# Two-layer transformer trunk with pooling mixer, attention and squared-ReLU MLPs

A Trainium2 kernel in Tile, and a series of changes to it. Each change is traced through the code, then its result is given.

The kernel runs two layers on 512 tokens of width 1024: a windowed pooling mixer and an MLP, then causal attention over 16 heads and a second MLP. Weights and activations are split into a high and a low float32r part by ScalarE and VectorE, and TensorE adds products of these parts in PSUM banks drawn from one pool of eight. The down projection treats 28 of its 32 row blocks in five groups by a seven-product scheme, whose operands `left` and `right` prepare two products ahead. Many matrices are stored with the even columns of a block before the odd ones, and `woven`, `unwoven` and `halves` convert between that order and the natural one. Tile derives the semaphore waits between conflicting reads and writes from the order in which the code records them.

## The inputs

The reference program's inputs, by name, type and shape:

~~~text
x: float32 [1, 512, 1024]
pool_w: float32 [1, 4, 256, 256]
pool_scale: float32 [1, 1024]
w_q: float32 [1, 1024, 1024]
w_kv: float32 [1024, 2048]
kv_norm_g: float32 [1024]
w_o: float32 [1, 1024, 1024]
w_up: float32 [2, 1024, 4096]
w_down: float32 [2, 4096, 1024]
mix_pre_g: float32 [2, 1024]
mix_post_g: float32 [2, 1024]
mlp_pre_g: float32 [2, 1024]
mlp_post_g: float32 [2, 1024]
~~~

## The kernel

This version passes the check below. Parts that the changes do not touch are left out, as marked.

~~~python
from contextlib import ExitStack, nullcontext
from functools import partial
import numpy as np
import concourse.bass as bass
import concourse.tile as tile
from concourse import mybir
from concourse._compat import with_exitstack
F32 = mybir.dt.float32
F32R = mybir.dt.float32r
ACT = mybir.ActivationFunctionType
ALU = mybir.AluOpType
P = 128
D = 1024
S = 512
T = S // P
KC = D // P
FF = 4096
NJ = FF // P
GRP = 4
GROUPS = (2, 3, 3, 3, 3)
MOST = max(GROUPS)
LOADS = {2: (0, 0), 3: (0, 1), 4: (1, 1), 5: (1, 0)}, {2: (0,), 4: (1,)}
HEADS = 16
HD = 64
PAIRS = HEADS // 2
WINDOWS = (2, 4, 8, 16)
EPS = 1e-6
TINY = 1e-24
TS = [slice(t * P, (t + 1) * P) for t in range(T)]
NS = [slice(0, 512), slice(512, 1024)]
def halves(x, n=1):
    return x.rearrange("p (h a b) -> p h a b", h=n, a=2)
def unwoven(x, n=1):
    return x.rearrange("p (h b a) -> p h a b", h=n, a=2)
def woven(x, c, n=S):
    at = c.start // n * n
    return x[:, at : at + n].rearrange("p (a b) -> p b a", a=2)[:, (c.start - at) // 2 : (c.stop - at) // 2]
SEG = {3: (0, 512), 2: (512, 384), 1: (896, 256), 0: (1152, 128)}
NSEG = 1280
MIX_ORDER = [
# ... lines 41 to 47 left out
ATT_ORDER = [
# ... lines 49 to 52 left out
SPLIT_ORDER = """o2 o3 o4 o5 o6 o7 v00 v01 k0 q0 v02 k1 q1 v03 k2 q2 v20 k3 q3 v21 k4 q4 v30 k5 q5 v31
    k6 q6 k7 q7""".split()
END_ORDER = [
# ... lines 56 to 64 left out
def last_steps(text):
    return [(w[0], [int(c) for c in w[1:]]) for w in text.split()]
MLP_ORDER = [
# ... lines 68 to 78 left out
def trunk(ctx, tc, x, bands, grow, pw, wup, wdn, wq, wk, wv, wo, out):
    nc = tc.nc
    pool = lambda name, bufs=1, **kw: ctx.enter_context(tc.tile_pool(name=name, bufs=bufs, **kw))
    keep = pool("keep")
    work = pool("work")
    wts = pool("wts")
    psum = pool("psum", 8, space=bass.MemoryType.PSUM)
    dram = pool("dram", space=bass.MemoryType.DRAM)
    uid = [0]
    def name(s):
        uid[0] += 1
        return f"{s}{uid[0]}"
    def ps():
        return psum.tile([P, 512], F32, tag="ps", name=name("ps"))
    xt = [keep.tile([P, D], F32, tag=f"x{t}", name=f"x{t}") for t in range(T)]
    eye = keep.tile([P, P + 4 * KC], F32, tag="eye", name="eye")
    ident, gc = eye[:, :P], eye[:, P:]
    nc.sync.dma_start(xt[0], x[TS[0], :])
    mhalf = keep.tile([P, 1], F32, tag="mhalf", name="mhalf")
    nc.vector.memset(mhalf, -0.5)
    xn3 = work.tile([P, 3, D], F32, tag="xn3", name="xn3")
    turn = [0]
    def xn_tile():
        turn[0] += 1
        return xn3[:, turn[0] % 3]
    def spare_tile():
        return work.tile([P, D], F32, tag="spare", name=name("spare"))
    rows = []
    def gain_row(r, t=None):
        t = work.tile([P, D], F32, tag="grow", name=name("grow")) if t is None else t
        rows.append(nc.sync.dma_start(t, grow[r : r + 1, :].broadcast_to((P, D))))
        return t
    behind, latest = {}, {}
    def weight(src, tiles, scaled=None, raw=None):
        if raw is None:
            raw = wts.tile([P, D], F32, tag="raw", bufs=2, name=name("raw"))
        nc.sync.dma_start(raw, src)
        def later(engine):
            return tc.issue_after(behind[engine].ins) if engine in behind else nullcontext()
        if scaled is not None:
# ... lines 119 to 127 left out
        def scaled(raw):
            m = max(n, 4)
            for k in range(m):
                c, at = raw[:, k * D // m : (k + 1) * D // m], lo + k * n // m
                nc.scalar.mul(c, c, gc[:, at : at + 1])
        return scaled
    gate, queue, made, ahead, dn_pool, att_pool, dn_raw = [False], [], {}, 4, [None], [None], {}
    def want(key, src, scaled=None):
        queue.append((key, src, scaled))
    def place(k):
        if k[0] == "dn":
            return dn_pool[0].pop(0)
        if k == ("o", 6):
            both = att_pool[0].tile([P, 2, D], F32R, tag="v", bufs=2, name=name("w"))
        else:
            count[0] += 1
            fourth = k[0] in "vkqo" and count[0] % 4 == 0 or k[0] == "up" and k[2] == 1
            both = wts.tile([P, 2, D], F32R, tag="wx" if fourth else "w", bufs=1 if fourth else 3, name=name("w"))
        return [both[:, 0], both[:, 1]]
    apart, kept, going = [], {}, []
    def split_apart(mp):
        if going and going[0] is not None and going[0][1] == 3:
            k, _, raw, hi, _ = going.pop(0)
            kept[k] = dram.tile([2, P, D], F32, tag=f"kept{len(kept)}", name=name("kept"))
            for n, t in enumerate((hi.bitcast(F32), raw)):
                latest["sp"] = nc.sync.dma_start(kept[k][n], t)
        if apart:
            k, src, scaled = apart.pop(0)
            n = len(apart) % 5
            if n < 3:
                raw = mp.tile([P, D], F32, tag="apart", bufs=3, name=name("apart"))
            else:
                raw = spare_tile() if n == 3 else work.tile([P, D], F32, tag="grow", name=name("apart"))
# ... lines 161 to 174 left out
    def make():
        k, src, scaled = queue.pop(0)
        if k in kept:
            made[k] = place(k)
            for n, t in enumerate(made[k]):
                latest["sp"] = nc.sync.dma_start(t.bitcast(F32), kept[k][n])
            return
        made[k] = weight(src, place(k), scaled, dn_raw.pop(k, None))
    def fill(n=1):
        if gate[0]:
            behind.update(latest)
        for _ in range(n):
            if queue and len(made) < ahead and (queue[0][0][0] != "dn" or dn_pool[0]):
                make()
    def get(key):
        while key not in made:
            make()
        return made.pop(key)
    for l in range(2):
        if l == 1:
# ... lines 195 to 211 left out
            asked = {x[0]: x for x in queue[n:]}
            for what in SPLIT_ORDER:
                key = (what[0], *(int(c) for c in what[1:]))
                apart.append(asked.pop(key))
            assert sorted(asked) == [("o", 0), ("o", 1)]
            queue[n - GRP : n + GRP] = queue[n : n + GRP - 1] + queue[n - GRP : n] + queue[n + GRP - 1 : n + GRP]
        for j in range(NJ):
            want(("up", l, j), wup[l, j])
        for j in range(NJ - GRP, NJ):
            want(("dn", l, j), wdn[l, j * P * D : (j + 1) * P * D].rearrange("(p d) -> p d", p=P))
    def split(src, hi, lo):
        latest["act"] = nc.scalar.copy(hi, src)
        latest["dve"] = nc.vector.tensor_tensor(out=lo, in0=src, in1=hi.bitcast(F32), op=ALU.subtract)
    def square_sum(src, junk, st, col):
        latest["act"] = nc.scalar.activation(junk, src, ACT.Square, scale=D**-0.5, accum_out=st[:, col : col + 1])
    def total(st, col, eps, op=ALU.add, engine=None):
        (engine or nc.gpsimd).tensor_scalar(
            out=st[:, col + 2 : col + 3], in0=st[:, col : col + 1], scalar1=st[:, col + 1 : col + 2],
            scalar2=eps, op0=ALU.add, op1=op,
        )
    def power(st, col):
        r = st[:, col + 3 : col + 4]
        latest["pool"] = nc.gpsimd.tensor_tensor(out=r, in0=st[:, col + 2 : col + 3], in1=mhalf, op=ALU.pow)
        return r
    def mm3(dst, ah, al, bh, bl, start, stop):
        nc.tensor.matmul(dst, ah, bh, start=start, stop=False)
        nc.tensor.matmul(dst, ah, bl, start=False, stop=False)
        nc.tensor.matmul(dst, al, bh, start=False, stop=stop)
    xnh = keep.tile([P, KC, S], F32R, tag="xnh", name="xnh")
    xnl = keep.tile([P, KC, S], F32R, tag="xnl", name="xnl")
    mlp_eps, normed_by, early = {}, {}, []
    class Update:
        def __init__(self, t, gpost, scaled, eps=EPS, gpre=None, final=False, xn=None, gcol=None):
            self.t, self.gpost, self.scaled, self.eps = t, gpost, scaled, eps
            self.gpre, self.gcol, self.final = gpre, gcol, final
            self.xn = xn_tile() if xn is None else xn
            self.st = keep.tile([P, 8], F32, tag=f"stat{t}", bufs=4, name=name("stat"))
            self.summed, self.held = False, {}
            self.cuts = NS
            if final and t == T - 1:
                self.cuts, self.scaled = [NS[0], slice(512, 768), slice(768, 1024)], xn_tile()
        def squares_of(self, n, y):
            square_sum(y, self.xn[:, self.cuts[n]], self.st, (0, 1, 4)[n])
            if n == 1 and len(self.cuts) > 2:
                total(self.st, 0, self.eps)
        def product(self, n, y, within=False):
            cut = self.cuts[n]
            if within:
                self.held[n] = y
            out = y if within else self.scaled[:, cut]
            return nc.vector.tensor_tensor(out=out, in0=y, in1=self.gpost[:, cut], op=ALU.mult)
        def first_total(self, engine=None):
            total(self.st, 0, self.eps, engine=engine)
            self.summed = True
# ... lines 266 to 280 left out
        def add_apart(self, n):
            x, cut = xt[self.t], self.cuts[n]
            part = self.scaled[:, cut]
            nc.scalar.mul(part, self.held.pop(n), self.r)
            nc.gpsimd.tensor_tensor(out=x[:, cut], in0=part, in1=x[:, cut], op=ALU.add)
        def squares_of_x(self, n):
            cut = self.cuts[n]
            square_sum(xt[self.t][:, cut], self.xn[:, cut], self.st, 4 + n)
        def second_total(self, engine=None):
            if self.gpre is None and self.gcol is None:
                total(self.st, 4, EPS, engine=engine)
# ... lines 292 to 294 left out
        def rstd(self):
            normed_by[self.t] = self
            if not self.summed:
                self.second_total()
            self.r = power(self.st, 4)
        def homogeneous_eps(self):
            m, q, r = self.st[:, 6:7], self.st[:, 0:1], self.r
            e = mlp_eps[self.t] = keep.tile([P, 1], F32, tag=f"eps{self.t}", bufs=2, name=name("eps"))
# ... lines 303 to 313 left out
        def transposes(self, h):
# ... lines 315 to 318 left out
            return pt
        def parts(self, h, pt):
            ks = slice(4 * h, 4 * h + 4)
            return pt.rearrange("p (k c) -> p k c", k=4), xnh[:, ks, TS[self.t]], xnl[:, ks, TS[self.t]]
        def high(self, h, pt):
            v, hi, lo = self.parts(h, pt)
            if self.gcol is None:
                latest["act"] = nc.scalar.copy(hi, v)
                return
            for c in range(4):
                k = self.gcol + 4 * h + c
                latest["act"] = nc.scalar.mul(hi[:, c], v[:, c], gc[:, k : k + 1])
        def low(self, h, pt):
            v, hi, lo = self.parts(h, pt)
            if self.gcol is None:
                latest["dve"] = nc.vector.tensor_tensor(out=lo, in0=v, in1=hi.bitcast(F32), op=ALU.subtract)
                return
            for c in range(4):
                k = self.gcol + 4 * h + c
                latest["dve"] = nc.vector.scalar_tensor_tensor(
                    out=lo[:, c], in0=v[:, c], scalar=gc[:, k : k + 1], in1=hi[:, c].bitcast(F32),
                    op0=ALU.mult, op1=ALU.subtract,
                )
        def transpose(self):
            for h in range(2):
                pt = self.transposes(h)
                self.high(h, pt)
                self.low(h, pt)
    pending = {}
    def need(*tiles):
        for t in tiles:
            if t in pending:
                pending.pop(t).transpose()
    def contract(lhs, w, y, first, tiles):
        last = len(lhs) - 1
        for t in tiles:
# ... lines 355 to 364 left out
    def finish(l, lhs, w, y, update):
        ups = [update(t, y[t]) for t in range(T)]
        bank, sums = {}, {}
        def within(t):
            return l == 1 and t >= T - 2
# ... lines 370 to 378 left out
        def evacuate(t, n):
            part = y[t][:, ups[t].cuts[n]]
            src = bank.pop((t, n))
            total = sums[t, n] = src if within(t) else part
            nc.vector.tensor_tensor(out=total, in0=src, in1=part, op=ALU.add)
        def add(t, n, apart=False):
            (ups[t].add_apart if apart else ups[t].add_part)(n)
            if l == 1 and (t, n) != (T - 1, 1):
                cut = NS[1] if t == T - 1 and n == 2 else ups[t].cuts[n]
                nc.sync.dma_start(out[TS[t], cut], xt[t][:, cut])
        def transposes(t, h):
            bank["t", t, h] = ups[t].transposes(h)
# ... lines 391 to 405 left out
    def y_tiles():
        return [work.tile([P, D], F32, tag=f"y{t}", name=name(f"y{t}")) for t in range(T)]
    class Seven:
        PRODUCTS = (
            (0, "r11", "w11", 0, 0), (1, "s3", "t3", 1, 1), (0, "s2", "t2", 1, 0), (1, "r22", "t4", 1, 0),
            (0, "s1", "t1", 1, 1), (2, "r12", "w21", 0, 0), (0, "s4", "w22", 0, 1),
        )
        def __init__(self, l, first, n, mp):
            self.l, self.first, self.n, self.mp = l, first, n, mp
            self.banks, self.written, self.operands = {}, None, {}
        def load(self, second, half=None):
            n = self.n
            if second:
                self.w2 = xn3.rearrange("p n d -> p (n d)").rearrange("p (h n c) -> p h n c", h=2, n=MOST)
            elif not half:
                self.w1 = self.mp.tile([P, 2, MOST, 512], F32, tag="w1", name=name("w1"))
            w, size = self.w2 if second else self.w1, P * n * 512
            src = wdn[self.l, self.first * P * D + 2 * second * size :][: 2 * size]
            src = src.rearrange("(h p n c) -> p h n c", h=2, p=P, n=n)
            halves = slice(0, 2) if half is None else slice(half, half + 1)
            nc.sync.dma_start(w[:, halves, :n], src[:, halves])
        def squares(self):
            self.r = self.mp.tile([P, 2, MOST, S], F32, tag="r", bufs=2, name=name("r"))
        def part(self, b):
            return self.r[:, b % 2, b // 2]
        def left(self, i):
            n, key = self.n, self.PRODUCTS[i][1]
            lo, hi = slice(0, S // 2), slice(S // 2, S)
            r11, r21, r12, r22 = (self.r[:, k, :n, h] for k in range(2) for h in (lo, hi))
            if i == 0:
                self.s1 = self.mp.tile([P, MOST, S // 2], F32, tag="s1", name=name("s1"))
            s1 = self.s1[:, :n]
            sub = lambda out, x, y, op=ALU.subtract: nc.vector.tensor_tensor(out=out, in0=x, in1=y, op=op)
            if key == "s3":
                sub(s1, r21, r22, ALU.add)
                sub(r21, r11, r21)
                sub(r11, s1, r11)
            elif key == "r22":
                sub(r11, r12, r11)
            src = {"r11": r11, "s3": r21, "s2": r11, "r22": r22, "s1": s1, "r12": r12, "s4": r11}[key]
            a = self.mp.tile([P, 2, MOST, S // 2], F32R, tag="a", bufs=2, name=name("a"))
            split(src, a[:, 0, :n], a[:, 1, :n])
            return a
        def right(self, i):
            n, key = self.n, self.PRODUCTS[i][2]
            w11, w12, w21, w22 = (w[:, h, :n] for w in (self.w1, self.w2) for h in range(2))
            if i == 0:
                self.e = self.mp.tile([P, MOST, 512], F32, tag="e", name=name("e"))
            e = self.e[:, :n]
            combine = lambda out, x, y, op=ALU.subtract: nc.vector.tensor_tensor(out=out, in0=x, in1=y, op=op)
            if key == "t3":
                combine(e, w22, w12)
            elif key == "t2":
                combine(e, e, w11, ALU.add)
            elif key == "t4":
                combine(e, w21, e)
            elif key == "t1":
                combine(w12, w12, w11)
            src = {"w11": w11, "t3": e, "t2": e, "t4": e, "t1": w12, "w21": w21, "w22": w22}[key]
            w = self.mp.tile([P, 2, MOST, 512], F32R, tag="w", bufs=2, name=name("w"))
            split(src, w[:, 0, :n], w[:, 1, :n])
            return w
        def make(self, i):
            self.operands[i] = self.left(i), self.right(i)
        def product(self, i, y, first):
            a, w = self.operands.pop(i)
            at, _, _, tokens, half = self.PRODUCTS[i]
# ... lines 473 to 488 left out
    def mlp(l, mp, update):
# ... lines 490 to 497 left out
        def up(j, pu=None):
            if pu is None:
                pu = ps()
                up_block(pu, get(("up", l, j)), slice(0, S))
                n = 1
            else:
                n = 2
            if j < plain:
                g = max(g for g, f in enumerate(firsts) if f <= j)
                r = groups[g].part(j - firsts[g])
            else:
                r = mp.tile([P, S], F32, tag="rp", name=name("rp"))
            nc.scalar.activation(halves(r, n), unwoven(pu, n), ACT.Relu)
            nc.scalar.activation(r, r, ACT.Square)
            if j >= plain:
                if j < plain + 3:
                    if j == plain:
                        squares.append(mp.tile([P, 3, 2, S], F32R, tag="r", bufs=2, name=name("sq")))
                    a = squares[0][:, j - plain]
                else:
                    a = work.tile([P, 2, S], F32R, tag="spare", name=name("sq"))
                split(r, a[:, 0], a[:, 1])
                squares.append((a[:, 0], a[:, 1]))
# ... lines 521 to 523 left out
        if l == 0:
            apart_hi[0] = wts.tile([P, 2, D], F32R, tag="wx", name=name("wx"))
# ... lines 526 to 544 left out
        for g, group in enumerate(groups):
# ... lines 546 to 556 left out
            for i in range(7):
                group.product(i, y, written if g == 0 else None)
                if 7 * g + i in steps:
                    with tc.issue_after(latest["act"].ins), tc.issue_after(latest["dve"].ins):
                        split_apart(mp)
                if ups:
                    up(ups.pop(0))
                if i + 2 < 7:
                    group.make(i + 2)
                elif coming:
                    coming.make(i + 2 - 7)
                elif i == 5:
                    piece = lambda tag, k, bufs=1: mp.tile([P, k, D], F32R, tag=tag, bufs=bufs, name=name("dn"))
                    w, e, x = piece("w1", 3), piece("e", 1), piece("w", 3, 2)
                    c = piece("apart", 1, 3)[:, 0]
                    dn_raw["dn", l, NJ - 2] = mp.tile([P, D], F32, tag="apart", bufs=3, name=name("dn"))
                    dn_raw["dn", l, NJ - 1] = mp.tile([P, D], F32, tag="apart", bufs=3, name=name("dn"))
                    dn_pool[0] = [[w[:, 0], w[:, 1]], [w[:, 2], e[:, 0]], [c, x[:, 2]], [x[:, 0], x[:, 1]]]
                if coming and i in LOADS[l]:
                    coming.load(*LOADS[l][i])
                if l == 0:
                    behind.update(latest)
                fill(1 + (coming is None and i == 6))
        assert not apart and not going
        gpost = gain_row((R_MLP_POST0, R_MLP_POST1)[l])
        count[0] = GRP - 1
        w = [get(("dn", l, j)) for j in range(plain, NJ)]
        dn_pool[0] = None
        fill(ahead)
        finish(l, squares[1:], w, y, lambda t, y: update(t, y, gpost))
    def up_block(pu, w, cols, last=False, ks=range(KC)):
        wh = w[0].rearrange("p (k c) -> p k c", k=KC)
        wl = w[1].rearrange("p (k c) -> p k c", k=KC)
        def moving(x, k):
            return woven(x[:, k], cols, cols.stop - cols.start)
        def low(k):
            nc.tensor.matmul(pu[:, cols], wl[:, k, :], moving(xnh, k), start=False, stop=k == KC - 1)
        for k in ks:
# ... lines 595 to 598 left out
        if last:
            for k in range(KC):
                low(k)
    with tc.tile_pool(name="mix0", bufs=1, reuse_waits="tile") as mp:
        warm = mp.tile([P, 512], mybir.dt.bfloat16, tag="warm", name="warm")
        nc.gpsimd.memset(warm, 0.0)
        BW = P + max(WINDOWS)
        NW, REACH = len(WINDOWS), max(WINDOWS)
        half = NW * BW // 2
        packed = mp.tile([P, half + NW * REACH], F32, tag="band", name="band")
        with tc.manual_schedule(engines={mybir.EngineType.Activation}):
            nc.scalar.dma_start(packed, bands)
            nc.scalar.preload_act_table_set("sigmoid_and_others")
        later = packed[:, :half].bitcast(mybir.dt.bfloat16).rearrange("p (w c) -> p w c", w=NW)
        first = packed[:, half:].rearrange("p (w c) -> p w c", w=NW)
        row = mp.tile([P, D], F32, tag="row", name="row")
        nc.vector.memset(row[:, NS[0]], 0.0)
        nc.gpsimd.memset(row[:, NS[1]], 0.0)
        ones = mp.tile([P, P], F32, tag="ones", name="ones")
        nc.gpsimd.memset(ones, 1.0)
        at = D + P + 4 * KC
        wpool = [mp.tile([P, n], F32, tag=f"pw{i}", name=f"pw{i}") for i, n in enumerate((at, D))]
        nc.scalar.dma_start(row[:1], grow[R_SCALE : R_SCALE + 1, :])
        with tc.manual_schedule(engines={mybir.EngineType.SP}):
            nc.sync.dma_start(xt[1], x[TS[1], :])
            nc.sync.dma_start(wpool[0], pw[:, :at])
            nc.sync.dma_start(xt[2], x[TS[2], :])
            nc.sync.dma_start(wpool[1], pw[:, at:])
            nc.sync.dma_start(xt[3], x[TS[3], :])
            gpost = gain_row(R_MIX_POST0)
            gpre0 = gain_row(R_MLP_PRE0, spare_tile())
        scale = mp.tile([P, D], F32, tag="scale", name="scale")
        junk = mp.tile([P, D], F32, tag="junk", name="junk")
        pwarm = ps()
        left, stats, ups, ys, own = {}, {}, {}, {}, {}
        BLOCKS = [range(0, 3), range(3, 6), range(6, 8)]
        def busy(n):
            for _ in range(n):
                nc.tensor.matmul(pwarm, warm[:, :P], warm, start=True, stop=True)
        def scale_row(n):
            left["r", n] = ps()
            nc.tensor.matmul(left["r", n], ones, row[:, NS[n]], start=True, stop=True)
        def scale_copy(n):
            nc.scalar.copy(scale[:, NS[n]], left.pop(("r", n)))
        def linear(i):
            for b in range(4):
                k, g = C_MIX_PRE0 * KC + 4 * i + b, 2 * i + b // 2
                w = wpool[i][:, b * 256 : (b + 1) * 256]
                nc.vector.scalar_tensor_tensor(
                    out=w, in0=w, scalar=wpool[0][:, D + P + k : D + P + k + 1],
                    in1=scale[:, g * 256 : (g + 1) * 256],
                    op0=ALU.mult, op1=ALU.mult,
                )
        def first_squares(t, n=None):
            if t not in stats:
                stats[t] = keep.tile([P, 8], F32, tag=f"stat{t}", bufs=4, name=name("stat"))
            if n is None:
                nc.vector.memset(stats[t][:, 1:2], 0.0)
                square_sum(xt[t], junk, stats[t], 0)
            elif n == 1:
                src = xt[t][:, NS[n]]
                nc.vector.tensor_tensor_reduce(
                    out=junk[:, NS[n]], in0=src, in1=src, scale=1.0 / D, scalar=0.0, op0=ALU.mult, op1=ALU.add,
                    accum_out=stats[t][:, 1:2],
                )
            else:
                square_sum(xt[t][:, NS[n]], junk[:, NS[n]], stats[t], n)
        def first_norm(t):
            total(stats[t], 0, EPS, engine=nc.vector if t < 2 else None)
            left["v", t] = power(stats[t], 0)
        def own_band(t):
            own[t] = mp.tile([P, NW, BW], F32, tag=f"own{t}", name=f"own{t}")
            r = left.pop(("v", t))
            if t:
                for g in (slice(NW // 2, NW), slice(0, NW // 2)):
                    nc.vector.tensor_scalar(out=own[t][:, g], in0=later[:, g], scalar1=r, scalar2=None, op0=ALU.mult)
                return
            for dst, src in ((own[t][:, :, REACH:], later[:, :, REACH:]), (own[t][:, :, :REACH], first)):
                g = slice(NW // 2, NW)
                nc.vector.tensor_scalar(out=dst[:, g], in0=src[:, g], scalar1=r, scalar2=None, op0=ALU.mult)
                g = slice(0, NW // 2)
                nc.scalar.mul(dst[:, g], src[:, g], r)
        def pooled(t, i):
            left["p", t, i] = ps()
            for c, cb in enumerate(BLOCKS[i]):
                g = cb // 2
                nc.tensor.matmul(
                    left["p", t, i][:, c * BW : (c + 1) * BW], xt[t][:, cb * P : (cb + 1) * P],
                    own[t][:, g], start=True, stop=True,
                )
        def copied(t, i):
            if t not in ys:
                ys[t] = mp.tile([P, KC, BW], F32, tag=f"y{t}", name=f"y{t}")
# ... lines 692 to 696 left out
        def reached(t, h):
            b = slice(4 * h, 4 * h + 4)
            first = ys[t][:, b, : max(WINDOWS)]
            nc.vector.tensor_tensor(out=first, in0=first, in1=ys[t - 1][:, b, P:], op=ALU.add)
        def mixed(t, h):
            if t not in ups:
                xn = mp.tile([P, D], F32, tag="xn", name="xn") if t == T - 1 else None
                ups[t] = Update(t, gpost, mp.tile([P, D], F32, tag=f"m{t}", name=f"m{t}"), gpre=gpre0, xn=xn)
# ... lines 705 to 710 left out
        def transposes(t, h):
            left["t", t, h] = ups[t].transposes(h)
        def load_up(j):
            k, src, _ = queue.pop(0)
            assert k == ("up", 0, j)
            if j < 2:
                raw = wts.tile([P, D], F32, tag="raw", bufs=2, name=name("raw"))
            else:
                raw = mp.tile([P, D], F32, tag=f"raw{j}", name=name("raw"))
            nc.sync.dma_start(raw, src)
            left["L", j] = raw, place(k)
        def high_up(j):
            raw, (hi, lo) = left["L", j]
            latest["act"] = nc.scalar.copy(hi, raw)
        def low_up(j):
            raw, (hi, lo) = left["L", j]
            latest["dve"] = nc.vector.tensor_tensor(out=lo, in0=raw, in1=hi.bitcast(F32), op=ALU.subtract)
        def half_up(j):
            early.append((ps(), left.pop(("L", j))[1]))
            up_block(*early[j], slice(0, S // 2))
# ... lines 731 to 751 left out
    with tc.tile_pool(name="mlp0", bufs=1, reuse_waits="tile") as mp:
        mlp(0, mp, lambda t, y, gpost: Update(t, gpost, y, mlp_eps[t]))
    with tc.tile_pool(name="att", bufs=1, reuse_waits="tile") as ap:
        att_pool[0] = ap
        def value_tile(u):
            return ap.tile([P, T, 4, 2, HD], F32R, tag="v", bufs=2, name=name("v"))
        def value_parts(v, s, src):
            pv4 = src.rearrange("p (h d) -> p h d", h=4)
            nc.scalar.copy(v[:, s, :, 0, :], pv4)
            nc.vector.tensor_tensor(
                out=v[:, s, :, 1, :], in0=pv4, in1=v[:, s, :, 0, :].bitcast(F32), op=ALU.subtract
            )
        half_w, half_bank = [], {}
        def half_values(i, part):
# ... lines 766 to 769 left out
            for s in part:
                if i == 0:
                    half_bank[s] = ps()
                for k in range(4 * i, 4 * i + 4):
                    (wh, wl), c = half_w[k // 2], NS[k % 2]
                    mm3(
                        half_bank[s], xnh[:, k, TS[s]], xnl[:, k, TS[s]], woven(wh, c), woven(wl, c), k == 0, k == KC - 1
                    )
                if i == 1:
                    for u in range(2):
                        value_parts(vs[u][1], s, half_bank[s][:, u * 256 : u * 256 + 256])
            if i == 1 and T - 1 in part:
                fill(ahead)
        def values(u, part):
            if u not in vs:
                vs[u] = [get(("v", u, h)) for h in range(2)], value_tile(u)
            w, v = vs[u]
            for s in part:
                pv = ps()
                for k in range(KC):
                    c = slice((k % 4) * 256, (k % 4) * 256 + 256)
                    mm3(
                        pv[:, :256], xnh[:, k, TS[s]], xnl[:, k, TS[s]],
                        woven(w[k // 4][0], c, 256), woven(w[k // 4][1], c, 256), k == 0, k == KC - 1,
                    )
                value_parts(v, s, pv[:, :256])
        started = {}
        def start(key, n):
            started[key] = ps(), get(key), n
            up_block(*started[key][:2], slice(0, S), ks=range(n))
        def project(key):
            if key in started:
                pq, w, n = started.pop(key)
                up_block(pq, w, slice(0, S), ks=range(n, KC))
            else:
                pq = ps()
                up_block(pq, get(key), slice(0, S))
            return pq
        def qk_tile(tag):
            return ap.tile([P, S], F32R, tag=tag, name=name(tag))
        half = [slice(0, HD), slice(HD, P)]
        def queries_keys(p, which="kq"):
            for what in which:
                src = project((what, p))
                hi, lo = qk_tile(f"{what}h"), qk_tile(f"{what}l")
                if what == "q":
                    src, high, low = unwoven(src), halves(hi), halves(lo)
                else:
                    src = src.rearrange("p (c d a) -> p d a c", d=2, a=2)
                    high, low = (x.rearrange("p (d a c) -> p d a c", d=2, a=2) for x in (hi, lo))
                latest["act"] = nc.scalar.copy(high, src)
                latest["dve"] = nc.vector.tensor_tensor(out=low, in0=src, in1=high.bitcast(F32), op=ALU.subtract)
                qk.setdefault(p, []).append((hi, lo))
                fill()
        begin = ap.tile([P, NSEG], mybir.dt.bfloat16, tag="begin", name="begin")
        us = [ap.tile([P, NSEG + 1], F32, tag=f"u{a}", name=f"u{a}") for a in range(2)]
        with tc.issue_after(latest["pool"].ins):
            nc.gpsimd.memset(begin, 0.0)
            for lo, n in SEG.values():
# ... lines 829 to 837 left out
        class Head:
            SCORES = (((3,), 0), ((2,), 512), ((1, 0), 896))
            TURNS = ((0,), (1, 3), (2,))
            def __init__(self, qk, p, a):
                self.qk, self.p, self.a, self.u = qk, p, a, us[a]
                self.pz, self.pt, self.parts, self.to = {}, {}, {}, {}
# ... lines 844 to 852 left out
            def for_(self, b):
                if b not in self.to:
                    if not self.to:
                        self.w = ap.tile([P, NSEG], F32, tag="w", bufs=2, name=name("w"))
# ... lines 857 to 860 left out
            def scan(self):
                self.e = ap.tile([P, NSEG], F32, tag="e", name=name("e"))
# ... lines 863 to 866 left out
            def weigh(self):
                nc.vector.tensor_tensor(out=self.w, in0=self.w, in1=self.e, op=ALU.mult)
            def turn(self, b):
# ... lines 870 to 872 left out
                hi, lo = (
                    ap.tile([P, n], F32R, tag=f"{x}{n}", bufs=4 if n == S else 2, name=name(x)) for x in ("ah", "al")
                )
                for s in self.TURNS[b]:
                    self.parts[s] = hi, lo, c
                    for i in range(s, T):
                        at = SEG[i][0] + s * P
                        nc.tensor.transpose(pt[:, c : c + P], self.w[:, at : at + P], ident)
                        c += P
                self.pt[b] = pt[:, :n], hi, lo
            def high(self, b):
                src, hi, lo = self.pt[b]
                latest["act"] = nc.scalar.copy(halves(hi), unwoven(src))
            def low(self, b):
                src, hi, lo = self.pt[b]
                latest["dve"] = nc.vector.tensor_tensor(
                    out=halves(lo), in0=unwoven(src), in1=halves(hi).bitcast(F32), op=ALU.subtract
                )
            def products(self, v):
                po = self.po = ps()
                for s in range(T):
                    c = self.parts[s][2]
                    for n in range(2):
                        nc.tensor.matmul(
                            po[:, s * P :], v[:, s, (2 * self.p + self.a) % 4].rearrange("p a d -> p (a d)"),
                            woven(self.parts[s][n], slice(c, c + S - s * P), self.parts[s][n].shape[1]),
                            start=n == 0 and s == 0, stop=n == 1 and s == T - 1,
                        )
            def out_low(self, o):
                nc.scalar.copy(o[half[self.a], :], self.po[half[1], :])
            def out(self, o):
                own = half[self.a]
                nc.vector.tensor_tensor(out=o[own, :], in0=self.po[half[0], :], in1=o[own, :], op=ALU.add)
        def scores(hs, b):
            (kh, kl), (qh, ql) = hs[0].qk
            for x in hs:
                x.pz[b] = ps()
            o = 0
            for i in Head.SCORES[b][0]:
                n = SEG[i][1]
                for m, (x, y) in enumerate(((qh, kh), (qh, kl), (ql, kh))):
                    for h in hs:
                        own = half[h.a]
                        nc.tensor.matmul(
                            h.pz[b][:, o : o + n], x[own, TS[i]], woven(y[own], slice(0, n)), start=m == 0, stop=m == 2,
                        )
                o += n
        def weights(p):
            hs = [Head(qk[p], p, a) for a in range(2)]
            for b in range(3):
                scores(hs, b)
            with tc.manual_schedule(engines={mybir.EngineType.Activation}):
                for x in hs:
                    for b in range(3):
                        x.against(b)
                    for b in range(3):
                        x.for_(b)
                    x.scan()
                    x.weigh()
            return hs
# ... lines 933 to 938 left out
        def pair_tile(p):
            if p < PAIRS - 1:
                both = ap.tile([P, D], F32R, tag="ohl", bufs=5, name=name("ohl"))
            else:
                both = ap.tile([P, NSEG], F32R, tag="e", name=name("ohl"))[:, :D]
            return both[:, NS[0]], both[:, NS[1]]
        def o_tile():
            return ap.tile([P, S], F32, tag="o", name=name("o"))
# ... lines 947 to 955 left out
        def out_proj(u, tiles):
            if u not in wos:
                wos[u] = [get(("o", 2 * u + c)) for c in range(2)]
            contract([os[2 * u + c] for c in range(2)], wos[u], y, u == 0, tiles)
        def end():
# ... lines 961 to 963 left out
            bank, o, ups, up = {}, {}, {}, {}
            def projected(t, n, pairs, first, stop):
                if first:
                    bank[t, n] = ps()
# ... lines 968 to 974 left out
            def added(t, n):
                part = y[t][:, NS[n]]
                nc.vector.tensor_tensor(out=part, in0=bank.pop((t, n)), in1=part, op=ALU.add)
            def update(t):
                if t not in ups:
                    ups[t] = Update(t, gpost1, y[t], gcol=C_MLP_PRE1 * KC)
                return ups[t]
            def products(q, a):
                heads[q][a].products(vs[q // 2][1])
            def out_low(q, a):
                if q not in o:
                    o[q] = o_tile() if q == p else us[0][:, :S]
                heads[q][a].out_low(o[q])
            def high(q):
                os[q] = pair_tile(q)
                latest["act"] = nc.scalar.copy(os[q][0], o[q])
            def low(q):
                latest["dve"] = nc.vector.tensor_tensor(
                    out=os[q][1], in0=o[q], in1=os[q][0].bitcast(F32), op=ALU.subtract
                )
            def transposes(t, h):
                bank["t", t, h] = ups[t].transposes(h)
            def taken(*key):
                return queue.pop([k for k, _, _ in queue].index(key))
            def load_out(c, parts):
# ... lines 1000 to 1002 left out
                for n in parts:
                    if c == 7:
                        w[c][n] = ap.tile([P, NSEG], F32R, tag="w", bufs=2, name=name("w"))[:, :D]
                    nc.sync.dma_start(w[c][n].bitcast(F32), kept["o", c][n])
            def load_up(j):
                src = taken("up", 1, j)[1]
                up[j] = wts.tile([P, D], F32, tag="raw", bufs=2, name=name("raw"))
                nc.sync.dma_start(up[j], src)
            def high_up(j):
                up[j] = up[j], place(("up", 1, j))
                latest["act"] = nc.scalar.copy(up[j][1][0], up[j][0])
            def low_up(j):
                raw, (hi, lo) = up[j]
                latest["dve"] = nc.vector.tensor_tensor(out=lo, in0=raw, in1=hi.bitcast(F32), op=ALU.subtract)
            def half_up(j):
                early.append((ps(), up[j][1]))
                up_block(*early[j], slice(0, S // 2), j == 2)
# ... lines 1020 to 1045 left out
        def until(key):
            while key not in made:
                make()
        qk, heads, gpost1 = {}, {}, None
        def step(what, i, part):
            nonlocal gpost1
            if what == "H":
# ... lines 1053 to 1081 left out
    with tc.tile_pool(name="mlp1", bufs=1, reuse_waits="tile") as mp:
        mlp(1, mp, lambda t, y, gpost: Update(t, gpost, y, mlp_eps[t], final=True))
def pooling_bands():
# ... lines 1085 to 1087 left out
    for w in WINDOWS:
        inside = ((s <= t) & (s > t - w)).astype(np.float32)
        before = ((s - P > t - w).astype(np.float32) / np.float32(w))[:, : max(WINDOWS)]
        first.append((inside / np.minimum(t + 1, w).astype(np.float32) - eye)[:, : max(WINDOWS)])
        later.extend((inside / np.float32(w) - eye, before))
    bits = np.ascontiguousarray(np.concatenate(later, axis=1)).view(np.uint32)
    assert not (bits & 0xFFFF).any()
    packed = np.ascontiguousarray((bits >> 16).astype(np.uint16)).view(np.float32)
    return np.concatenate([packed, *first], axis=1).astype(np.float32)
def grouped(w):
    w, parts, at = w.reshape(2, NJ, P, 2, 512), [], 0
    for n in GROUPS:
        own = w[:, at : at + 2 * n].reshape(2, n, 2, P, 2, 512)
        parts.append(own.transpose(0, 2, 4, 3, 1, 5).reshape(2, -1))
        at += 2 * n
    return np.concatenate([*parts, w[:, at:].reshape(2, -1)], 1)
def kernel(x, pool_w, pool_scale, w_q, w_kv, kv_norm_g, w_o, w_up, w_down,
           mix_pre_g, mix_post_g, mlp_pre_g, mlp_post_g):
    import concourse.bacc as bacc
    from concourse.bass_utils import run_bass_kernel_spmd
    a = {k: np.asarray(v) for k, v in locals().items() if not k.startswith(("bacc", "run"))}
    col = lambda g: g.reshape(KC, P).T
    blocks = lambda w, n: w.reshape(KC, P, -1, n).transpose(2, 1, 0, 3)
    apart = lambda w, n=S: w.reshape(*w.shape[:-1], -1, n // 2, 2).swapaxes(-1, -2).reshape(w.shape)
    wv = np.concatenate([
        blocks(w, n).reshape(-1, P, c, D).transpose(0, 2, 1, 3).reshape(4, P, D)
        for w, n, c in ((apart(a["w_kv"][:, D : D + 512]), 512, 4), (apart(a["w_kv"][:, D + 512 :], 256), 256, 2))
    ])
    pw = a["pool_w"][0].reshape(2, 4, P, 256).transpose(0, 2, 1, 3).reshape(2, P, D)
    gains = np.concatenate([
        col(a["mix_pre_g"][0]), col(a["kv_norm_g"]), col(a["mix_pre_g"][1]), col(a["mlp_pre_g"][1])
    ], 1)
    arrays = {
        "x": a["x"][0],
        "bands": pooling_bands(),
        "grow": np.stack([
            a["pool_scale"][0], a["mix_post_g"][0], a["mlp_pre_g"][0], a["mlp_post_g"][0],
            a["mix_post_g"][1], a["mlp_post_g"][1],
        ]),
        "pw": np.concatenate([pw[0], np.eye(P, dtype=np.float32), gains, pw[1]], 1),
        "wup": np.stack([blocks(w, P).reshape(NJ, P, D) for w in a["w_up"]]),
        "wdn": grouped(apart(a["w_down"])),
        "wq": blocks(a["w_q"][0], P).reshape(PAIRS, P, D),
        "wk": blocks(a["w_kv"][:, :D], P).reshape(PAIRS, P, D),
        "wv": wv,
        "wo": apart(a["w_o"][0]).reshape(PAIRS, P, D),
    }
    nc = bacc.Bacc("TRN2", target_bir_lowering=False, num_devices=1, dynamic_dma_scratch_size=256)
    given, args = {}, []
    for key, v in arrays.items():
        v = np.ascontiguousarray(v)
        given[f"in_{key}"] = v
        args.append(nc.dram_tensor(f"in_{key}", v.shape, mybir.dt.from_np(v.dtype), kind="ExternalInput").ap())
    args.append(nc.dram_tensor("out_0", (S, D), F32, kind="ExternalOutput").ap())
    with tile.TileContext(nc, schedule_with_timeline_sim=True) as tc:
        trunk(tc, *args)
    r = run_bass_kernel_spmd(nc, [given], core_ids=[0])
    return np.asarray(r.results[0]["out_0"]).reshape(1, S, D)
~~~

## The check

Each version is built for the chip and then run in the instruction-level simulator with its race detector on. The run must end, and the outputs must be finite and agree with the reference within bounds. A version can fail by a data race (a PSUM bank conflict among them), a semaphore race, a deadlock, NaN or inf, wrong values, a read of memory that it has not written, or a refusal by the build. The simulator fills memory that was never written with NaN and refuses most reads of bytes that still belong to an earlier tile. Tile gives a tile its slot at its first write; tiles of one tag take their slots in the order in which the code first writes them, while other ready work may be reordered; a deadlock over slots is found when the kernel is built.

## Change 1, to the kernel above

~~~diff
--- before.py
+++ after.py
@@ -19,7 +19,6 @@
 GRP = 4
 GROUPS = (2, 3, 3, 3, 3)
 MOST = max(GROUPS)
-LOADS = {2: (0, 0), 3: (0, 1), 4: (1, 1), 5: (1, 0)}, {2: (0,), 4: (1,)}
 HEADS = 16
 HD = 64
 PAIRS = HEADS // 2
@@ -84,6 +83,7 @@
     wts = pool("wts")
     psum = pool("psum", 8, space=bass.MemoryType.PSUM)
     dram = pool("dram", space=bass.MemoryType.DRAM)
+    nc.scalar.preload_act_table_set("sigmoid_and_others")
     uid = [0]
     def name(s):
         uid[0] += 1
@@ -218,7 +218,7 @@
         for j in range(NJ):
             want(("up", l, j), wup[l, j])
         for j in range(NJ - GRP, NJ):
-            want(("dn", l, j), wdn[l, j * P * D : (j + 1) * P * D].rearrange("(p d) -> p d", p=P))
+            want(("dn", l, j), wdn[l, j])
     def split(src, hi, lo):
         latest["act"] = nc.scalar.copy(hi, src)
         latest["dve"] = nc.vector.tensor_tensor(out=lo, in0=src, in1=hi.bitcast(F32), op=ALU.subtract)
@@ -413,17 +413,14 @@
         def __init__(self, l, first, n, mp):
             self.l, self.first, self.n, self.mp = l, first, n, mp
             self.banks, self.written, self.operands = {}, None, {}
-        def load(self, second, half=None):
+        def load(self, second):
             n = self.n
             if second:
-                self.w2 = xn3.rearrange("p n d -> p (n d)").rearrange("p (h n c) -> p h n c", h=2, n=MOST)
-            elif not half:
-                self.w1 = self.mp.tile([P, 2, MOST, 512], F32, tag="w1", name=name("w1"))
-            w, size = self.w2 if second else self.w1, P * n * 512
-            src = wdn[self.l, self.first * P * D + 2 * second * size :][: 2 * size]
-            src = src.rearrange("(h p n c) -> p h n c", h=2, p=P, n=n)
-            halves = slice(0, 2) if half is None else slice(half, half + 1)
-            nc.sync.dma_start(w[:, halves, :n], src[:, halves])
+                w = self.w2 = xn3
+            else:
+                w = self.w1 = self.mp.tile([P, MOST, D], F32, tag="w1", name=name("w1"))
+            src = wdn[self.l, self.first : self.first + 2 * n].rearrange("(n k) p d -> k p n d", k=2)
+            nc.sync.dma_start(w[:, :n], src[1 if second else 0])
         def squares(self):
             self.r = self.mp.tile([P, 2, MOST, S], F32, tag="r", bufs=2, name=name("r"))
         def part(self, b):
@@ -448,7 +445,7 @@
             return a
         def right(self, i):
             n, key = self.n, self.PRODUCTS[i][2]
-            w11, w12, w21, w22 = (w[:, h, :n] for w in (self.w1, self.w2) for h in range(2))
+            w11, w12, w21, w22 = (w[:, :n, h] for w in (self.w1, self.w2) for h in NS)
             if i == 0:
                 self.e = self.mp.tile([P, MOST, 512], F32, tag="e", name=name("e"))
             e = self.e[:, :n]
@@ -563,6 +560,10 @@
                     up(ups.pop(0))
                 if i + 2 < 7:
                     group.make(i + 2)
+                    if i + 2 == 4 and coming:
+                        coming.load(0)
+                    if i + 2 == 6 and coming:
+                        coming.load(1)
                 elif coming:
                     coming.make(i + 2 - 7)
                 elif i == 5:
@@ -572,8 +573,6 @@
                     dn_raw["dn", l, NJ - 2] = mp.tile([P, D], F32, tag="apart", bufs=3, name=name("dn"))
                     dn_raw["dn", l, NJ - 1] = mp.tile([P, D], F32, tag="apart", bufs=3, name=name("dn"))
                     dn_pool[0] = [[w[:, 0], w[:, 1]], [w[:, 2], e[:, 0]], [c, x[:, 2]], [x[:, 0], x[:, 1]]]
-                if coming and i in LOADS[l]:
-                    coming.load(*LOADS[l][i])
                 if l == 0:
                     behind.update(latest)
                 fill(1 + (coming is None and i == 6))
@@ -606,9 +605,6 @@
         NW, REACH = len(WINDOWS), max(WINDOWS)
         half = NW * BW // 2
         packed = mp.tile([P, half + NW * REACH], F32, tag="band", name="band")
-        with tc.manual_schedule(engines={mybir.EngineType.Activation}):
-            nc.scalar.dma_start(packed, bands)
-            nc.scalar.preload_act_table_set("sigmoid_and_others")
         later = packed[:, :half].bitcast(mybir.dt.bfloat16).rearrange("p (w c) -> p w c", w=NW)
         first = packed[:, half:].rearrange("p (w c) -> p w c", w=NW)
         row = mp.tile([P, D], F32, tag="row", name="row")
@@ -620,6 +616,7 @@
         wpool = [mp.tile([P, n], F32, tag=f"pw{i}", name=f"pw{i}") for i, n in enumerate((at, D))]
         nc.scalar.dma_start(row[:1], grow[R_SCALE : R_SCALE + 1, :])
         with tc.manual_schedule(engines={mybir.EngineType.SP}):
+            nc.sync.dma_start(packed, bands)
             nc.sync.dma_start(xt[1], x[TS[1], :])
             nc.sync.dma_start(wpool[0], pw[:, :at])
             nc.sync.dma_start(xt[2], x[TS[2], :])
@@ -670,8 +667,7 @@
             own[t] = mp.tile([P, NW, BW], F32, tag=f"own{t}", name=f"own{t}")
             r = left.pop(("v", t))
             if t:
-                for g in (slice(NW // 2, NW), slice(0, NW // 2)):
-                    nc.vector.tensor_scalar(out=own[t][:, g], in0=later[:, g], scalar1=r, scalar2=None, op0=ALU.mult)
+                nc.vector.tensor_scalar(out=own[t], in0=later, scalar1=r, scalar2=None, op0=ALU.mult)
                 return
             for dst, src in ((own[t][:, :, REACH:], later[:, :, REACH:]), (own[t][:, :, :REACH], first)):
                 g = slice(NW // 2, NW)
@@ -1094,13 +1090,6 @@
     assert not (bits & 0xFFFF).any()
     packed = np.ascontiguousarray((bits >> 16).astype(np.uint16)).view(np.float32)
     return np.concatenate([packed, *first], axis=1).astype(np.float32)
-def grouped(w):
-    w, parts, at = w.reshape(2, NJ, P, 2, 512), [], 0
-    for n in GROUPS:
-        own = w[:, at : at + 2 * n].reshape(2, n, 2, P, 2, 512)
-        parts.append(own.transpose(0, 2, 4, 3, 1, 5).reshape(2, -1))
-        at += 2 * n
-    return np.concatenate([*parts, w[:, at:].reshape(2, -1)], 1)
 def kernel(x, pool_w, pool_scale, w_q, w_kv, kv_norm_g, w_o, w_up, w_down,
            mix_pre_g, mix_post_g, mlp_pre_g, mlp_post_g):
     import concourse.bacc as bacc
@@ -1126,7 +1115,7 @@
         ]),
         "pw": np.concatenate([pw[0], np.eye(P, dtype=np.float32), gains, pw[1]], 1),
         "wup": np.stack([blocks(w, P).reshape(NJ, P, D) for w in a["w_up"]]),
-        "wdn": grouped(apart(a["w_down"])),
+        "wdn": apart(a["w_down"]).reshape(2, NJ, P, D),
         "wq": blocks(a["w_q"][0], P).reshape(PAIRS, P, D),
         "wk": blocks(a["w_kv"][:, :D], P).reshape(PAIRS, P, D),
         "wv": wv,
~~~

The change stores `w_down` as plain row blocks instead of the `grouped` layout, loads each coming group's `w1` and `xn3` whole after the current group's `make(4)` and `make(6)`, and moves the `bands` load and the table preload. Two things are to be checked: whether every read of the current group's `w1` and `xn3` precedes the load that overwrites it, and whether the rearranged `wdn` source delivers the blocks that `right` expects.

`right` reads `w11` at steps 0, 2 and 4 and `w12` at steps 1 and 4, where `combine(w12, w12, w11)` and its `split` are the last uses of `w1`. Steps 5 and 6 read only `w21` and `w22`, both in `xn3`. `coming.load(0)` is recorded directly behind `group.make(4)` and `coming.load(1)` behind `group.make(6)`. The new `w1` tile waits for the tag's one slot to be released, and the load into `xn3` waits on those readers. The loads fall at `i` = 2 and 4, and `coming.make(0)` follows at `i` = 5.

The host array is [2, 32, 128, 1024]. `"(n k) p d -> k p n d"` with `k=2` sends block `first` + 2n + k to plane k: even blocks to `w1`, odd ones to `xn3`. `part` files block b at `self.r[:, b % 2, b // 2]`, the same pairing. `w[:, :n, h]` over `NS` yields the two 512-column halves. The groups use 28 blocks, and `wdn[l, j]` supplies blocks 28 to 31. `bands` still fills `packed` before `own_band` reads it.

Verdict: it passes the check.

Result: the version passed the check.

## Change 2, to the kernel above

~~~diff
--- before.py
+++ after.py
@@ -790,7 +790,7 @@
                     c = slice((k % 4) * 256, (k % 4) * 256 + 256)
                     mm3(
                         pv[:, :256], xnh[:, k, TS[s]], xnl[:, k, TS[s]],
-                        woven(w[k // 4][0], c, 256), woven(w[k // 4][1], c, 256), k == 0, k == KC - 1,
+                        w[k // 4][0][:, c], w[k // 4][1][:, c], k == 0, k == KC - 1,
                     )
                 value_parts(v, s, pv[:, :256])
         started = {}
@@ -812,13 +812,8 @@
             for what in which:
                 src = project((what, p))
                 hi, lo = qk_tile(f"{what}h"), qk_tile(f"{what}l")
-                if what == "q":
-                    src, high, low = unwoven(src), halves(hi), halves(lo)
-                else:
-                    src = src.rearrange("p (c d a) -> p d a c", d=2, a=2)
-                    high, low = (x.rearrange("p (d a c) -> p d a c", d=2, a=2) for x in (hi, lo))
-                latest["act"] = nc.scalar.copy(high, src)
-                latest["dve"] = nc.vector.tensor_tensor(out=low, in0=src, in1=high.bitcast(F32), op=ALU.subtract)
+                latest["act"] = nc.scalar.copy(hi, src)
+                latest["dve"] = nc.vector.tensor_tensor(out=lo, in0=src, in1=hi.bitcast(F32), op=ALU.subtract)
                 qk.setdefault(p, []).append((hi, lo))
                 fill()
         begin = ap.tile([P, NSEG], mybir.dt.bfloat16, tag="begin", name="begin")
@@ -882,12 +877,10 @@
                 self.pt[b] = pt[:, :n], hi, lo
             def high(self, b):
                 src, hi, lo = self.pt[b]
-                latest["act"] = nc.scalar.copy(halves(hi), unwoven(src))
+                latest["act"] = nc.scalar.copy(hi, src)
             def low(self, b):
                 src, hi, lo = self.pt[b]
-                latest["dve"] = nc.vector.tensor_tensor(
-                    out=halves(lo), in0=unwoven(src), in1=halves(hi).bitcast(F32), op=ALU.subtract
-                )
+                latest["dve"] = nc.vector.tensor_tensor(out=lo, in0=src, in1=hi.bitcast(F32), op=ALU.subtract)
             def products(self, v):
                 po = self.po = ps()
                 for s in range(T):
@@ -895,7 +888,7 @@
                     for n in range(2):
                         nc.tensor.matmul(
                             po[:, s * P :], v[:, s, (2 * self.p + self.a) % 4].rearrange("p a d -> p (a d)"),
-                            woven(self.parts[s][n], slice(c, c + S - s * P), self.parts[s][n].shape[1]),
+                            self.parts[s][n][:, c : c + S - s * P],
                             start=n == 0 and s == 0, stop=n == 1 and s == T - 1,
                         )
             def out_low(self, o):
@@ -914,7 +907,7 @@
                     for h in hs:
                         own = half[h.a]
                         nc.tensor.matmul(
-                            h.pz[b][:, o : o + n], x[own, TS[i]], woven(y[own], slice(0, n)), start=m == 0, stop=m == 2,
+                            h.pz[b][:, o : o + n], x[own, TS[i]], y[own, :n], start=m == 0, stop=m == 2,
                         )
                 o += n
         def weights(p):
~~~

The change drops the `woven`, `unwoven` and `halves` views from `values`, `queries_keys`, `Head.high`, `Head.low`, `products` and `scores`, which now use plain column slices. Two things are to be checked: whether the columns of `hi` and `lo` in `queries_keys` stand in the token order that `scores` slices by `TS[i]`, and whether the plain slices in `values` match the column order of `wv` on the host.

`up_block` takes its moving operand from `woven(x[:, k], cols, cols.stop - cols.start)`. `parts` stores `xnh` in token order, so over 512 columns this view puts token 256a + b at position 2b + a. The Trainium skill, "TensorE: Matmul & The Clock Gate", gives a matmul as `lhsT.T @ rhs`, so output columns follow the moving operand. `nc.scalar.copy(hi, src)` now keeps that interleaving. `TS[0]`, columns 0 to 127, holds tokens 0–63 and 256–319. `scores` pairs them with `y[own, :n]`, 128 keys of the same mixture, while `values` builds each `s` from `xnh[:, k, TS[s]]`, tokens in order. In all 16 heads the weights meet values of other tokens.

`values` holds a second fault. `apart(a["w_kv"][:, D + 512 :], 256)` stores even columns before odd ones in each 256, and `w[k // 4][0][:, c]` leaves them so before `value_parts` cuts heads of 64. It reaches only heads 8–15, and each head's scores precede its `products`, so the score fault is met first.

Verdict: it gives wrong values.

Result: the version gave wrong values.

~~~text
output 0 (1, 512, 1024): relative error 5.524e-01 (under 2e-2 is asked for); farthest at (0, 111, 523): 3.624730348587036 for -2.0384302139282227
~~~

## Change 3, on top of change 1

~~~diff
--- before.py
+++ after.py
@@ -614,10 +614,11 @@
         nc.gpsimd.memset(ones, 1.0)
         at = D + P + 4 * KC
         wpool = [mp.tile([P, n], F32, tag=f"pw{i}", name=f"pw{i}") for i, n in enumerate((at, D))]
-        nc.scalar.dma_start(row[:1], grow[R_SCALE : R_SCALE + 1, :])
         with tc.manual_schedule(engines={mybir.EngineType.SP}):
+            nc.sync.dma_start(row[:1], grow[R_SCALE : R_SCALE + 1, :])
             nc.sync.dma_start(packed, bands)
-            nc.sync.dma_start(xt[1], x[TS[1], :])
+            for n in NS:
+                nc.sync.dma_start(xt[1][:, n], x[TS[1], n])
             nc.sync.dma_start(wpool[0], pw[:, :at])
             nc.sync.dma_start(xt[2], x[TS[2], :])
             nc.sync.dma_start(wpool[1], pw[:, at:])
@@ -652,16 +653,10 @@
             if n is None:
                 nc.vector.memset(stats[t][:, 1:2], 0.0)
                 square_sum(xt[t], junk, stats[t], 0)
-            elif n == 1:
-                src = xt[t][:, NS[n]]
-                nc.vector.tensor_tensor_reduce(
-                    out=junk[:, NS[n]], in0=src, in1=src, scale=1.0 / D, scalar=0.0, op0=ALU.mult, op1=ALU.add,
-                    accum_out=stats[t][:, 1:2],
-                )
             else:
                 square_sum(xt[t][:, NS[n]], junk[:, NS[n]], stats[t], n)
         def first_norm(t):
-            total(stats[t], 0, EPS, engine=nc.vector if t < 2 else None)
+            total(stats[t], 0, EPS)
             left["v", t] = power(stats[t], 0)
         def own_band(t):
             own[t] = mp.tile([P, NW, BW], F32, tag=f"own{t}", name=f"own{t}")
~~~

The change moves the `row` load to the head of the sync queue's `manual_schedule` block, splits the `xt[1]` load in two, and computes the second half's squares with `square_sum` and every first `total` on GpSimd. Two things are to be checked: whether the load into `row[:1]` lands after both memsets of `row`, and whether columns 0 and 1 of `stats[t]` hold equally scaled sums before `total` reads them.

Both memsets of `row`, one on VectorE for `NS[0]` and one on GpSimd for `NS[1]`, are recorded before `nc.sync.dma_start(row[:1], grow[R_SCALE : R_SCALE + 1, :])`. The load covers partition 0 of both halves, so it overlaps both writes and Tile makes it wait for each. Neither memset depends on the sync queue, so holding that queue there closes no circle. `scale_row` reads `row` afterwards and sums the gain row with 127 rows of zeros.

`square_sum` runs `ACT.Square` with `scale=D**-0.5`. The Trainium skill, "ScalarE: Activation LUTs", gives `func(scale * in + bias)`, so each element contributes x²/1024. Calls with `n` = 0 and `n` = 1 cover columns 0–511 and 512–1023 and write columns 0 and 1 of `stats[t]` with that scale; the whole-row form sets column 1 to zero. The two loads of `xt[1]` cover the same two ranges, and each sum waits for the loads that it reads. `total` adds both columns and `EPS` on GpSimd, and `power` reads column 2 after it.

Verdict: it passes the check.

Result: the version passed the check.

## Change 4, to the kernel above

~~~diff
--- before.py
+++ after.py
@@ -655,29 +655,16 @@
             if n is None:
                 nc.vector.memset(stats[t][:, 1:2], 0.0)
                 square_sum(xt[t], junk, stats[t], 0)
-            elif n == 1:
-                src = xt[t][:, NS[n]]
-                nc.vector.tensor_tensor_reduce(
-                    out=junk[:, NS[n]], in0=src, in1=src, scale=1.0 / D, scalar=0.0, op0=ALU.mult, op1=ALU.add,
-                    accum_out=stats[t][:, 1:2],
-                )
             else:
                 square_sum(xt[t][:, NS[n]], junk[:, NS[n]], stats[t], n)
         def first_norm(t):
-            total(stats[t], 0, EPS, engine=nc.vector if t < 2 else None)
+            total(stats[t], 0, EPS)
             left["v", t] = power(stats[t], 0)
         def own_band(t):
             own[t] = mp.tile([P, NW, BW], F32, tag=f"own{t}", name=f"own{t}")
             r = left.pop(("v", t))
-            if t:
-                for g in (slice(NW // 2, NW), slice(0, NW // 2)):
-                    nc.vector.tensor_scalar(out=own[t][:, g], in0=later[:, g], scalar1=r, scalar2=None, op0=ALU.mult)
-                return
-            for dst, src in ((own[t][:, :, REACH:], later[:, :, REACH:]), (own[t][:, :, :REACH], first)):
-                g = slice(NW // 2, NW)
-                nc.vector.tensor_scalar(out=dst[:, g], in0=src[:, g], scalar1=r, scalar2=None, op0=ALU.mult)
-                g = slice(0, NW // 2)
-                nc.scalar.mul(dst[:, g], src[:, g], r)
+            for dst, src in [(own[t], later)] + ([(own[t][:, :, :REACH], first)] if t == 0 else []):
+                nc.vector.tensor_scalar(out=dst, in0=src, scalar1=r, scalar2=None, op0=ALU.mult)
         def pooled(t, i):
             left["p", t, i] = ps()
             for c, cb in enumerate(BLOCKS[i]):
@@ -773,7 +760,7 @@
                 for k in range(4 * i, 4 * i + 4):
                     (wh, wl), c = half_w[k // 2], NS[k % 2]
                     mm3(
-                        half_bank[s], xnh[:, k, TS[s]], xnl[:, k, TS[s]], woven(wh, c), woven(wl, c), k == 0, k == KC - 1
+                        half_bank[s], xnh[:, k, TS[s]], xnl[:, k, TS[s]], wh[:, c], wl[:, c], k == 0, k == KC - 1
                     )
                 if i == 1:
                     for u in range(2):
~~~

The change takes the second half's squares with `square_sum`, runs the first `total` on GpSimd, writes `own[t]` with whole-tile vector instructions, and reads `wh` and `wl` by plain slices in `half_values`. Two things are to be checked: whether the columns of `own[0]` below `REACH` end up holding the scaled `first`, and whether `wh[:, c]` and `wl[:, c]` give value columns in the order that attention uses.

For `t == 0` the list holds `(own[t], later)` and then `(own[t][:, :, :REACH], first)`. Both are VectorE instructions recorded in that order, and the second overlaps columns 0 to 15 of the first, so Tile keeps the write-after-write order. `pooled` reads after both and finds the scaled `first` there. The two squares share `scale=D**-0.5`, so `total` adds like terms.

On the host, `apart(a["w_kv"][:, D : D + 512])` reshapes each 512 columns to (256, 2) and swaps the axes: position 256a + b holds column 2b + a. Splitting into `hi` and `lo` is elementwise and keeps this order. With `wh[:, c]` and `wl[:, c]`, column j of `half_bank[s]` is therefore value column 2j for j < 256 and 2(j − 256) + 1 above. `value_parts` takes `half_bank[s][:, u * 256 : u * 256 + 256]`: heads 0–3 receive all 256 even columns, heads 4–7 all the odd ones. Head 0 holds the even columns of heads 0 and 1. The rows of `wo` keep natural order, so the output projection weights the wrong value components.

Verdict: it gives wrong values.

Result: the version gave wrong values.

~~~text
output 0 (1, 512, 1024): relative error 5.050e-01 (under 2e-2 is asked for); farthest at (0, 481, 36): 4.987860679626465 for -2.029346227645874
~~~
